# A change to a kernel

A Trainium2 kernel in raw Bass. Each change is traced through the code before it is run; then its result is given, and at the end why.

## The inputs

From the reference program:

~~~python
D_MODEL = 1024
BATCH = 1
SEQ = 512
DEPTH = 1
MIX_WIDTH = D_MODEL
ATTN_WIDTH = D_MODEL // 2
GDN_WIDTH = MIX_WIDTH - ATTN_WIDTH
DIFF_HEAD_DIM = 128
DIFF_QK_DIM = DIFF_HEAD_DIM // 2
DIFF_HEADS = ATTN_WIDTH // DIFF_HEAD_DIM
ATTN_BLOCK = 128
GDN_HEAD_DIM = 128
GDN_HEADS = GDN_WIDTH // GDN_HEAD_DIM
CONV_WIDTH = 4
GDN_CHUNK = 64
IN_COLS = 3 * ATTN_WIDTH + 4 * GDN_WIDTH + 2 * GDN_HEADS
N_KEYS = 128
N_EXPERTS = N_KEYS * N_KEYS
PEER_HEADS = 8
PEER_TOPK = 16
PEER_KEY_DIM = 256
PEER_HALF = PEER_KEY_DIM // 2
PEER_BLOCK = 128
MOD_CHUNKS = 6
NORM_EPS = 1e-6
NEG_INF = -1e30
kernel_name = "hymba_diffattn_gdn_peer_layer"
_drawn_inputs = setup_inputs
def setup_inputs(seed: int = 0) -> dict:
    key = jax.random.key(seed)
    ks = jax.random.split(key, 24)
    D = D_MODEL
    def nrm(k, shape, scale):
        return jax.random.normal(k, shape, jnp.float32) * scale
    dt = jnp.exp(jax.random.uniform(ks[10], (DEPTH, GDN_HEADS), jnp.float32,
                                    minval=math.log(1e-3), maxval=math.log(1e-1)))
    return {
        "x": nrm(ks[0], (BATCH, SEQ, D), 1.0),
        "c": nrm(ks[1], (BATCH, D), 1.0),
        "w_mod": nrm(ks[2], (DEPTH, D, MOD_CHUNKS * D), 0.5 * D ** -0.5),
        "b_mod": nrm(ks[3], (DEPTH, MOD_CHUNKS * D), 0.01),
        "pre_mix_gain": 1.0 + nrm(ks[4], (DEPTH, D), 0.02),
        "post_mix_gain": 1.0 + nrm(ks[5], (DEPTH, D), 0.02),
        "pre_ffn_gain": 1.0 + nrm(ks[6], (DEPTH, D), 0.02),
        "post_ffn_gain": 1.0 + nrm(ks[7], (DEPTH, D), 0.02),
        "w_in": nrm(ks[8], (DEPTH, D, IN_COLS), D ** -0.5),
        "conv_w": nrm(ks[9], (DEPTH, CONV_WIDTH, 3 * GDN_WIDTH), CONV_WIDTH ** -0.5),
        "a_log": jnp.log(jax.random.uniform(ks[11], (DEPTH, GDN_HEADS), jnp.float32,
                                             minval=1.0, maxval=16.0)),
        "dt_bias": dt + jnp.log(-jnp.expm1(-dt)),
        "lambda_q1": nrm(ks[12], (DEPTH, DIFF_QK_DIM), 0.1),
        "lambda_k1": nrm(ks[13], (DEPTH, DIFF_QK_DIM), 0.1),
        "lambda_q2": nrm(ks[14], (DEPTH, DIFF_QK_DIM), 0.1),
        "lambda_k2": nrm(ks[15], (DEPTH, DIFF_QK_DIM), 0.1),
        "attn_norm_gain": 1.0 + nrm(ks[16], (DEPTH, DIFF_HEAD_DIM), 0.02),
        "gdn_norm_gain": 1.0 + nrm(ks[17], (DEPTH, GDN_HEAD_DIM), 0.02),
        "w_out": nrm(ks[18], (DEPTH, MIX_WIDTH, D), MIX_WIDTH ** -0.5),
        "w_query": nrm(ks[19], (DEPTH, D, PEER_HEADS * PEER_KEY_DIM), D ** -0.5),
        "sub_keys": nrm(ks[20], (DEPTH, PEER_HEADS, 2, N_KEYS, PEER_HALF), PEER_HALF ** -0.5),
        "expert_down": nrm(ks[21], (DEPTH, N_EXPERTS, D), D ** -0.5),
        "expert_up": nrm(ks[22], (DEPTH, N_EXPERTS, D), D ** -0.5),
    }
def setup_inputs(seed=0):
    import zlib
    import numpy as np
    out = dict(_drawn_inputs(seed))
    spreads = {}
    factors = {'post_ffn_gain': 8.0, 'lambda_q2': 4.591, 'gdn_norm_gain': 3.018}
    for name, (base, spread) in spreads.items():
        noise = np.random.default_rng([zlib.crc32(name.encode()), seed]).standard_normal(out[name].shape)
        drawn = base * np.exp(spread * noise) if base else spread * noise
        out[name] = __import__('jax').numpy.asarray(drawn.astype(out[name].dtype))
    for name, factor in factors.items():
        out[name] = (out[name] * factor).astype(out[name].dtype)
    return out
~~~

## The kernel

This version passes the check below. Parts that the changes do not touch are left out, as marked.

~~~python
import math
from contextlib import ExitStack
import concourse.bass as bass
from concourse import mybir
F32 = mybir.dt.float32
F32R = mybir.dt.float32r
BF16 = mybir.dt.bfloat16
I32 = mybir.dt.int32
U32 = mybir.dt.uint32
ALU = mybir.AluOpType
ACT = mybir.ActivationFunctionType
AX_X = mybir.AxisListType.X
P = 128
D = 1024
SEQ = 512
KD = D // P
NB = SEQ // P
H = 4
HD = 128
QK = 64
CH = 64
# ... lines 22 to 24 left out
LOWEST = -3.4e38
LAMBDA_INIT = 0.8 - 0.6 * math.exp(0.0)
PH = 8
TOPK = 16
N_TILES = 128
T_VA, T_Z, T_KQ, T_GDN, T_OUT, T_QUERY = 0, 4, 8, 16, 28, 36
SLOT0 = T_KQ + 2
N_MOD = 48
T_DOWN = 52
T_UP = T_DOWN + N_TILES
# ... lines 35 to 53 stand in the diff
def build(nc, x, c, mod_tiles, mod_bias_col, gain_cols, in_tiles,
# ... lines 55 to 61 stand in the diff
            return ctx.enter_context(nc.semaphore(name))
        cursor = [17408]
        def at(name, shape, dt, offset=None):
            size = 2 if dt == BF16 else 4
            for n in shape[1:]:
                size *= n
            offset = cursor[0] if offset is None else offset
            cursor[0] = offset + (size + 31) // 32 * 32
            assert cursor[0] <= 229344, (name, cursor[0])
            return nc.alloc_sbuf_tensor_at(name, shape, dt, offset=offset)
        ident = at("ident", [P, P], F32)
# ... lines 73 to 76 left out
        small = at("small", [P, 64], F32)
        iota16 = at("iota16", [P, TOPK], BF16)
        iotaN = at("iotaN", [P, P], F32)
        gate_m_at = cursor[0]
        gate_m = at("gate_m", [P, D], F32)
        gate_f = at("gate_f", [P, D], F32)
        raw = at("raw", [P, RAW, D], F32)
        whi = at("whi", [P, SPLIT, D], F32R)
        wlo = at("wlo", [P, SPLIT, D], F32R)
# ... lines 86 to 88 left out
        phase = cursor[0]
# ... lines 90 to 98 left out
        kq = cursor[0]
# ... lines 100 to 158 left out
        ROW_BANK = [0, 2, 3, 1]
# ... lines 160 to 166 left out
        alog4 = gsm[:, 208:212]
        dt4 = gsm[:, 212:216]
# ... lines 169 to 183 stand in the diff
        best = at("best", [P, PH, TOPK], F32)
        pos = at("pos", [P, P], U32)
        posi = at("posi", [P, P], U32)
# ... lines 187 to 220 stand in the diff
        s_used = sem("split_used")
        s_x = sem("x_landed")
# ... lines 223 to 261 left out
        s_sc = sem("attn_scores")
# ... lines 263 to 318 left out
        s_qT = sem("query_copied")
        s_qs = sem("key_scores")
        s_S = sem("key_scores_copied")
        s_act = sem("gelu_done")
# ... lines 323 to 337 stand in the diff
        s_chi = sem("coef_hi")
        s_clo = sem("coef_lo")
        s_x1l = sem("x1_landed")
        s_idx = sem("sparse_picks_ready")
        s_asp = [sem(f"picked_acts_landed{i}") for i in range(2)]
        s_csp = sem("picked_coefs_ready")
        s_rowl = [sem(f"picked_row_pair_landed{i}") for i in range(ROWS // 2)]
# ... lines 345 to 356 left out
        def _(sp):
            dq = sp.dma_start
# ... lines 359 to 373 left out
            def load_raw(n, src):
                if n >= RAW:
                    sp.wait_ge(s_lo, n - RAW + 1)
                dq(raw[:, n % RAW, :], src).then_inc(s_raw[n % RAW], 16)
# ... lines 378 to 381 left out
            for dst, src in [(mrow[:, 0:48], conv_col),
# ... lines 383 to 386 left out
                dq(dst, src).then_inc(s_hc, 16)
            for n in range(4, T_OUT):
# ... lines 389 to 395 stand in the diff
                dq(xn[:, b, :], x[b]).then_inc(s_xr, 16)
            for n in range(4):
                load_raw(T_QUERY + n, query_tiles[n])
            for b in range(NB):
                sp.wait_ge(s_x1[b], 1)
                dq(x1_dram[b], xn[:, b, :]).then_inc(s_x1o, 16)
            sp.wait_ge(s_hlo, 2 * KD)
            sp.wait_ge(s_x1o, 16 * NB)
            dq(keys[:], keys_t).then_inc(s_key, 16)
            for n in range(4, 16):
# ... lines 406 to 412 stand in the diff
                        sp.wait_ge(s_act, t + 1)
                        dq(act_dram[t], aout[:, j % 2, :]).then_inc(s_ast[j % 2], 16)
# ... lines 415 to 457 stand in the diff
            sp.wait_ge(s_out, 16 * NB)
        @block.gpsimd
        def _(pool):
# ... lines 461 to 466 left out
            g.iota(rel[:], pattern=[[-1, 512]], base=384, channel_multiplier=1,
                   allow_small_or_imprecise_dtypes=True)
            g.iota(iota16[:], pattern=[[1, TOPK]], base=0, channel_multiplier=0,
# ... lines 470 to 476 stand in the diff
                            pattern=[[-1, P]], channel_multiplier=1).then_inc(s_pool, 1)
            def lo(n, j):
                pool.wait_ge(s_hi, n + 1)
                g.tensor_tensor(wlo[:, j % SPLIT, :], raw[:, j % RAW, :],
                                whi[:, j % SPLIT, :].bitcast(F32), ALU.subtract).then_inc(s_lo, 1)
            def lows(t0, t1):
# ... lines 483 to 503 stand in the diff
                g.drain()
                g.tensor_tensor(by_head(QKT[:, t, :]), by_head(QKT[:, t, :]), mask4(M_U),
# ... lines 506 to 538 left out
            lows(T_OUT, T_QUERY)
            pool.wait_ge(s_xr, 16 * NB)
# ... lines 541 to 557 stand in the diff
                for k in range(q * APICK, (q + 1) * APICK):
                    g.indirect_dma_start(
                        out=asp[:, k:k + 1], out_offset=None, in_=act_cells,
                        in_offset=bass.IndirectOffsetOnAxis(ap=idx_act[:, k:k + 1], axis=0)
                    ).then_inc(s_asp[q % 2], 16)
            def gather_rows(q):
                for k in range(q * APICK, (q + 1) * APICK):
                    if k >= ROWS:
                        pool.wait_ge(s_axpy, k - ROWS + 1)
                    g.indirect_dma_start(
                        out=rows[:, k % ROWS, :], out_offset=None, in_=expert_rows,
# ... lines 569 to 582 stand in the diff
                g.tensor_tensor(yo[:, b, :], yo[:, b, :], x1[:, b, :], ALU.add).then_inc(s_yo[b], 1)
        @block.scalar
        def _(act):
# ... lines 586 to 591 stand in the diff
            act.wait_ge(s_crow, 16)
            sc.activation(c_row[:], c_row[:], ACT.Silu).then_inc(s_cc, 1)
            act.wait_ge(s_x, 16 * NB)
            for b in range(NB):
                sc.activation(qkvT[:, 0:2, :], xn[:, b, :].rearrange("p (a n) -> p a n", a=2),
                              ACT.Square, accum_out=ssq[:, b:b + 1]).then_inc(s_ssq, 1)
# ... lines 598 to 788 left out
            def x1_square(b):
                act.wait_ge(s_x1[b], 1)
                sc.activation(osq[:, b * D:(b + 1) * D], xn[:, b, :], ACT.Square,
                              accum_out=ssq[:, b:b + 1]).then_inc(s_ssq, 1)
# ... lines 793 to 809 left out
            for n in range(16):
                act.wait_ge(s_used, T_QUERY + n + 1)
                if n >= 2:
# ... lines 813 to 875 stand in the diff
                    last = sc.activation(yo[:, b, w], ysp[:, w] if b == NG else bank[2 * b + half][:],
                                         ACT.Square, accum_out=ssq2[:, 2 * b + half:2 * b + half + 1])
# ... lines 878 to 892 left out
        @block.tensor
        def _(pe):
# ... lines 895 to 901 stand in the diff
                    w = slice(k * P, (k + 1) * P)
                    mm(out_bank[:], whi[:, slot, w], act_hi[:, k, :], start=(k == 0), stop=False)
                    mm(out_bank[:], whi[:, slot, w], act_lo[:, k, :], start=False, stop=False)
                    last = mm(out_bank[:], wlo[:, slot, w], act_hi[:, k, :], start=False,
                              stop=(k == KD - 1))
                last.then_inc(s_used, 1)
# ... lines 908 to 1217 left out
            for n in range(17):
                if n < 16:
                    split_wait(T_QUERY + n)
                    if n >= 4:
                        pe.wait_ge(s_qT, n - 3)
# ... lines 1223 to 1283 stand in the diff
                for j in range(4):
                    up_tile(i * 4 + j, j, False, False)
            for t in range(N_TILES - 4, N_TILES):
                up_tile(t, t % 4, False, t == N_TILES - 1)
        @block.vector
        def _(dve):
            v = nc.vector
            tt, ts, stt = v.tensor_tensor, v.tensor_scalar, v.scalar_tensor_tensor
# ... lines 1292 to 1647 left out
            for k in range(0, KD, 2):
# ... lines 1649 to 1651 left out
                ts(hfl2[:, (k + 1) % 4, :], bank[4 + (k + 1) % 4][:], acol[:, 1, k + 1:k + 2], bcol[:, 1, k + 1:k + 2],
                   ALU.mult, ALU.add).then_inc(s_hfo, 1)
                low(1, k, hfl2)
                low(1, k + 1, hfl2)
            dve.wait_ge(s_x1o, 16 * NB)
            for n in range(16):
# ... lines 1658 to 1719 stand in the diff
                for m, (op, arg) in enumerate([(ALU.logical_shift_right, 4), (ALU.bitwise_and, 15)]):
                    ts(posi[:], pos[:], arg, None, op)
                    v.drain()
                    v.tensor_copy(posf[:], posi[:])
# ... lines 1724 to 1797 stand in the diff
                    w = slice(k, k + APICK)
                    dve.wait_ge(s_asp[q % 2], 16 * APICK * (q // 2 + 1))
                    tt(csp[:, w], asp[:, w], gsp[:, w], ALU.mult).then_inc(s_csp, 1)
                v.drain()
                dve.wait_ge(s_rowl[k % ROWS // 2], 32 * (k // ROWS + 1))
                c = csp[:, k:k + 1]
                if k == 0:
                    ts(ysp[:], rows[:, 0, :], c, None, ALU.mult).then_inc(s_axpy, 1)
# ... lines 1806 to 1828 stand in the diff
                added += 1
            def out_mean(n):
# ... lines 1831 to 1898 left out
        "out_tiles": natural_tiles(a["w_out"][0]),
        "query_tiles": column_tiles(a["w_query"][0]),
        "keys_t": a["sub_keys"][0].reshape(2 * PH, P, P).transpose(2, 0, 1),
        "expert_tiles": np.concatenate([down, up]),
# ... lines 1903 to 1913 left out
~~~

## The check

Each version is built for the chip and then run in the instruction-level simulator with its race detector on. The run must end, and the outputs must be finite and agree with the reference within bounds. A version can fail by a data race, a semaphore race, a deadlock, NaN or inf, wrong values, a read of memory that it has not written, or a refusal by the build. The simulator fills memory that was never written with NaN and refuses most reads of bytes that still belong to an earlier tile.

## Change 1, to the kernel above

~~~diff
--- before.py
+++ after.py
@@ -35,19 +35,19 @@
 T_ALL = T_UP + N_TILES
 RAW = 4
 SPLIT = 2
-AHEAD = RAW + 1
-LEAD, BUILD, REST = 12, 16, (16, 12, 12)
-START = [LEAD + b * BUILD + sum(REST[:b]) for b in range(NB)]
+AHEAD = RAW + 2
+WSLOT = 4
+BEST = [9 + 24 * b for b in range(NB)]
 NG = NB - 1
 TD = NG * P
 ROWS = 8
 PICKS = PH * TOPK
 APICK = 8
-STORE = 8
-RING = 2
+MGROUP = 32
+DOWN_BANK = (6, 7, 4, 5)
+CELLS = N_TILES * P * TD
+SGROUP = 8
 FINISH = (3, 0, 1, 2)
-OH = 4
-TOK4 = 4
 def mod_order(m):
     half, r = divmod(m, 24)
     return (3 * half + r % 2, r // 2) if r < 16 else (3 * half + 2, r - 16)
@@ -55,7 +55,8 @@
           ba_w, conv_col, a_log, dt_bias, lambdas, head_gain_cols, out_tiles, query_tiles, keys_t,
           expert_tiles, out):
     act_dram = nc.dram_tensor("act_scratch", (N_TILES, P, SEQ), F32).ap()
-    gate_dram = nc.dram_tensor("gate_scratch", (N_TILES, P, TD), F32).ap()
+    gate_flat = nc.dram_tensor("gate_scratch", (CELLS + NG * P * PICKS,), F32).ap()
+    gate_dram = gate_flat[0:CELLS].rearrange("(n p t) -> n p t", n=N_TILES, p=P)
     x1_dram = nc.dram_tensor("x1_scratch", (NB, P, D), F32).ap()
     with ExitStack() as ctx:
         def sem(name):
@@ -169,15 +170,17 @@
         bank = [ctx.enter_context(nc.psum_tensor(f"bank{i}", [P, 512], F32)) for i in range(8)]
         cursor[0] = phase
         S = at("S", [P, NB, 2 * PH, P], F32)
-        stage = at("stage", [P, P, P], F32)
-        keys = at("keys", [P, 2 * PH, P], F32, cursor[0] - P * P * 4)
+        keys = at("keys", [P, 2 * PH, P], F32)
         qTs = at("qTs", [P, 2, SEQ], F32)
         hfl2 = at("hfl2", [P, 4, SEQ], F32)
-        cursor[0] = phase + (32 + 64) * 1024
+        zeros = at("zeros", [P, NB * SEQ], F32, kq)
+        cursor[0] = phase + 64 * 1024
+        whi4 = at("whi4", [P, WSLOT, D], F32R)
+        wlo4 = at("wlo4", [P, WSLOT, D], F32R)
+        late = cursor[0]
         aout = at("aout", [P, 2, SEQ], F32)
-        cand_at = cursor[0]
         cand = at("cand", [P, PH, 256], F32)
-        cursor[0] = cand_at + OH * TOK4 * 2 * P * 4
+        match = at("match", [P, PH, TOPK, TOPK], BF16)
         top = at("top", [P, 2 * PH, TOPK], F32)
         topi = at("topi", [P, 2 * PH, TOPK], U32)
         topf = at("topf", [P, 2 * PH, TOPK], BF16)
@@ -187,34 +190,30 @@
         posf = at("posf", [P, P], BF16)
         pick = at("pick", [P, 3, P], F32)
         gsum = at("gsum", [P, 2 * PH], F32)
-        pickT = at("pickT", [P, 4, P], F32)
-        gTh = at("gTh", [P, P], F32R)
-        ohJ = at("ohJ", [P, OH, TOK4 * P], F32R)
-        ohI = at("ohI", [P, OH * TOK4, 2, P], F32R, cand_at)
-        match = at("match", [P, PH, TOPK, TOPK], BF16, cand_at + PH * 256 * 4)
-        def ohE(b, slot):
-            return S[:, b, slot * TOK4:(slot + 1) * TOK4, :]
-        glo = at("glo", [P, RING * TOK4, P], F32, gate_m_at)
+        esp = at("esp", [P, P], F32)
+        first_u = at("first_u", [P, P], U32)
+        first_f = at("first_f", [P, P], F32)
+        cell = at("cell", [P, P], F32)
+        spare = at("spare", [P, P], F32)
+        idx_cell = at("idx_cell", [P, NG, P], U32)
+        merged = at("merged", [P, NG, P], F32)
         cursor[0] = phase
         a_in = at("a_in", [P, RAW, TD], F32)
         g_in = at("g_in", [P, RAW, TD], F32)
-        cursor[0] = phase + 16 * 1024
-        coef = at("coef", [P, 2, TD], F32)
-        chi = at("chi", [P, 2, TD], F32R)
-        clo = at("clo", [P, 2, TD], F32R)
-        cursor[0] = phase + 28 * 1024
-        x1 = at("x1", [P, NB, D], F32)
-        yo = at("yo", [P, NB, D], F32)
-        ysp = at("ysp", [P, D], F32)
-        rows = at("rows", [P, ROWS, D], F32)
-        picked_at = cursor[0] + 29 * 1024
-        esp = at("esp", [P, P], F32, picked_at)
+        coef = at("coef", [P, WSLOT, TD], F32)
+        chi = at("chi", [P, WSLOT, TD], F32R)
+        clo = at("clo", [P, WSLOT, TD], F32R)
         idx_row = at("idx_row", [P, P], U32)
         idx_act = at("idx_act", [P, P], U32)
         gsp = at("gsp", [P, P], F32)
         asp = at("asp", [P, P], F32)
+        assert cursor[0] <= phase + 32 * 1024
+        rows = at("rows", [P, ROWS, D], F32, phase + 32 * 1024)
+        x1 = at("x1", [P, NB, D], F32, late)
+        yo = at("yo", [P, NB, D], F32)
+        ysp = at("ysp", [P, D], F32)
         csp = at("csp", [P, P], F32)
-        tokcol = small[:, 60:61]
+        tokcol = small[:, 60:64]
         s_raw = [sem(f"raw_landed{i}") for i in range(RAW)]
         s_hi = sem("split_hi_ready")
         s_lo = sem("split_lo_ready")
@@ -323,15 +322,10 @@
         s_ast = [sem(f"act_stored{i}") for i in range(2)]
         s_best = sem("topk_best")
         s_gexp = sem("topk_exp")
-        s_pick = sem("picks_ready")
-        s_pkT = sem("picks_transposed")
-        s_pkc = sem("picks_copied")
-        s_oh = sem("onehots_ready")
-        s_ohl = sem("onehots_low_ready")
-        s_gp = sem("gate_products")
-        s_glo = sem("gate_products_low_copied")
-        s_gev = sem("gates_staged")
-        s_gst = sem("gates_stored")
+        s_zm = sem("zeros_made")
+        s_zst = sem("gate_cells_zeroed")
+        s_mrg = sem("merged_gates_ready")
+        s_sct = [sem(f"gate_groups_scattered{i}") for i in range(2)]
         s_ain, AIN0 = s_modl[0:4], 16 * 10
         s_gin, GIN0 = s_modl[4:8], 16 * 2
         s_cf = sem("coef_ready")
@@ -389,7 +383,13 @@
                 load_raw(n, in_tiles[n])
                 for m in range(2 * n + 8, min(2 * n + 10, N_MOD)):
                     load_mod(m)
-            for n in range(8):
+            for n in range(4):
+                load_raw(T_OUT + n, out_tiles[n])
+            gate_cells = gate_flat[0:CELLS].rearrange("(p q) -> p q", p=P)
+            sp.wait_ge(s_zm, 1)
+            for q in range(TD * P // (NB * SEQ)):
+                dq(gate_cells[:, q * NB * SEQ:(q + 1) * NB * SEQ], zeros[:]).then_inc(s_zst, 16)
+            for n in range(4, 8):
                 load_raw(T_OUT + n, out_tiles[n])
             sp.wait_ge(s_on, NB)
             for b in range(NB):
@@ -406,7 +406,7 @@
                 load_raw(T_QUERY + n, query_tiles[n])
             for n in range(AHEAD):
                 load_raw(T_DOWN + n, expert_tiles[n])
-            def down_tiles(t0, count, gates_of=None):
+            def down_tiles(t0, count):
                 with sp.Fori(0, count // 4) as i:
                     for j in range(4):
                         t = i * 4 + (t0 + j)
@@ -415,43 +415,38 @@
                         sp.wait_ge(s_lo, t + (T_DOWN + AHEAD - RAW + 1))
                         slot = (T_DOWN + AHEAD + j) % RAW
                         dq(raw[:, slot, :], expert_tiles[t + AHEAD]).then_inc(s_raw[slot], 16)
-                        if gates_of is not None:
-                            e = i * 64 + j * 16
-                            dq(gate_dram[bass.ds(e, 16), :, gates_of * P:(gates_of + 1) * P]
-                               .rearrange("i j t -> j i t"), stage[:, bass.ds(e, 16), :]).then_inc(s_gst, 16)
-            down_tiles(0, LEAD)
-            for b in range(NG):
-                down_tiles(START[b], BUILD)
-                lead = 0 if b == NG - 1 else REST[b] - STORE
-                if lead:
-                    down_tiles(START[b] + BUILD, lead)
-                sp.wait_ge(s_gev, RING + 32 * (b + 1))
-                down_tiles(START[b] + BUILD + lead, STORE, b)
-            done = START[b] + BUILD + STORE
-            sp.wait_ge(s_gst, 16 * STORE * NG)
+            def gates_in(t, j):
+                dq(a_in[:, j, :], act_dram[t, :, 0:TD]).then_inc(s_ain[j], 16)
+                dq(g_in[:, j, :], gate_dram[t]).then_inc(s_gin[j], 16)
+            down_tiles(0, N_TILES - 4)
+            sp.wait_ge(s_idx, 1)
             for r in range(2):
-                sp.wait_ge(s_ast[r], 16 * (done // 2))
+                sp.wait_ge(s_sct[r], 8 * PICKS * NG)
+            for r in range(2):
+                sp.wait_ge(s_ast[r], 16 * 4)
             for r in range(RAW):
-                dq(a_in[:, r, :], act_dram[r, :, 0:TD]).then_inc(s_ain[r], 16)
-                dq(g_in[:, r, :], gate_dram[r]).then_inc(s_gin[r], 16)
-            down_tiles(done, N_TILES - done)
+                gates_in(r, r)
+            down_tiles(N_TILES - 4, 4)
             for r in range(2):
                 sp.wait_ge(s_ast[r], 16 * (N_TILES // 2))
+            def up_tile(t, j, raw_more, gates_more):
+                slot = (T_UP + AHEAD + j) % RAW
+                if raw_more:
+                    sp.wait_ge(s_lo, t + (T_UP + AHEAD - RAW + 1))
+                    dq(raw[:, slot, :], expert_tiles[t + (N_TILES + AHEAD)]).then_inc(s_raw[slot], 16)
+                if gates_more:
+                    sp.wait_ge(s_cf, t + RAW)
+                    gates_in(t + 2 * RAW - 1, (j + RAW - 1) % RAW)
+            for r in range(RAW - 1):
+                sp.wait_ge(s_cf, r + 1)
+                gates_in(r + RAW, r)
+            with sp.Fori(0, N_TILES // 4 - 2) as i:
+                for j in range(4):
+                    up_tile(i * 4 + j, j, True, True)
             for b in range(NB):
                 dq(x1[:, b, :], x1_dram[b]).then_inc(s_x1l, 16)
-            def up_tile(t, j, more):
-                slot = (T_UP + AHEAD + j) % RAW
-                if more:
-                    sp.wait_ge(s_lo, t + (T_UP + AHEAD - RAW + 1))
-                    dq(raw[:, slot, :], expert_tiles[t + (N_TILES + AHEAD)]).then_inc(s_raw[slot], 16)
-                sp.wait_ge(s_cf, t + 1)
-                dq(a_in[:, j, :], act_dram[t + RAW, :, 0:TD]).then_inc(s_ain[j], 16)
-                dq(g_in[:, j, :], gate_dram[t + RAW]).then_inc(s_gin[j], 16)
-            with sp.Fori(0, N_TILES // 4 - 2) as i:
-                for j in range(4):
-                    up_tile(i * 4 + j, j, True)
-            for t in range(N_TILES - 8, N_TILES - 4):
-                up_tile(t, t % 4, t + AHEAD < N_TILES)
+            for t in range(N_TILES - 8, N_TILES):
+                up_tile(t, t % 4, t + AHEAD < N_TILES, t + 2 * RAW - 1 < N_TILES)
             for b in FINISH:
                 sp.wait_ge(s_yo[b], 1)
                 dq(out[b], yo[:, b, :]).then_inc(s_out, 16)
@@ -470,7 +465,7 @@
                    allow_small_or_imprecise_dtypes=True)
             g.iota(iotaN[:], pattern=[[1, P]], base=0, channel_multiplier=0,
                    allow_small_or_imprecise_dtypes=True)
-            g.iota(tokcol, pattern=[[0, 1]], base=NG * P, channel_multiplier=1,
+            g.iota(tokcol, pattern=[[P, NB]], base=0, channel_multiplier=1,
                    allow_small_or_imprecise_dtypes=True)
             g.drain()
             g.affine_select(out=ident[:], in_=ident[:], compare_op=ALU.not_equal, fill=1.0, base=0,
@@ -483,21 +478,11 @@
                 with pool.Fori(0, (t1 - t0) // RAW) as i:
                     for j in range(RAW):
                         lo(i * RAW + (t0 + j), t0 + j)
-            def lows_and_onehots(t0, b):
-                with pool.Fori(0, BUILD // RAW) as i:
-                    for j in range(RAW):
-                        lo(i * RAW + (t0 + j), t0 + j)
-                        for r in range(2):
-                            slot = 2 * j + r
-                            pool.wait_ge(s_oh, i * 8 + (32 * b + slot + 1))
-                            tok = bass.ds(i * 32 + slot * TOK4, TOK4)
-                            g.tensor_tensor(ohI[:, slot % OH * TOK4:(slot % OH + 1) * TOK4, 1, :],
-                                            ohE(b, slot % OH),
-                                            pickT[:, 3, tok].unsqueeze(2).to_broadcast([P, TOK4, P]),
-                                            ALU.mult).then_inc(s_ohl, 1)
             def by_head(ap):
                 return ap.rearrange("p (h n) -> p h n", h=H)
             lows(0, T_OUT)
+            pool.wait_ge(s_sc, H * NB)
+            g.memset(zeros[:], 0.0).then_inc(s_zm, 1)
             for t in range(0, NB, 2):
                 pool.wait_ge(s_arg, t + 1)
                 g.tensor_tensor(by_head(LM[:, t, :]), by_head(QKT[:, t, :]), mask4(M_INCL), ALU.mult)
@@ -541,17 +526,26 @@
             for b in (0, 2):
                 pool.wait_ge(s_yg, b // 2 + 1)
                 g.tensor_tensor(xn[:, b, :], xn[:, b, :], xs2[:, b, :], ALU.add).then_inc(s_x1[b], 1)
-            first = T_DOWN + LEAD
-            lows(T_QUERY, first)
-            lo(first, first)
-            for b in range(NG):
-                t = T_DOWN + START[b] + 1
-                lows_and_onehots(t, b)
-                lows(t + BUILD, t + BUILD + REST[b])
-            lows(T_DOWN + START[NG] + 1, T_UP + 1)
-            lo(T_UP + 1, T_UP + 1)
+            lows(T_QUERY, T_DOWN)
+            for n in range(T_DOWN, T_DOWN + 2):
+                pool.wait_ge(s_hi, n + 1)
+                g.tensor_tensor(wlo4[:, n % WSLOT, :], raw[:, n % RAW, :],
+                                whi4[:, n % WSLOT, :].bitcast(F32), ALU.subtract).then_inc(s_lo, 1)
             act_cells = act_dram.rearrange("n p s -> (n p s)").unsqueeze(1)
             expert_rows = expert_tiles.rearrange("n p d -> (n p) d")
+            gate_cells = gate_flat.unsqueeze(1)
+            pool.wait_ge(s_zst, 16 * TD * P // (NB * SEQ))
+            for b in range(NG):
+                for k in range(PICKS):
+                    if k % MGROUP == 0:
+                        pool.wait_ge(s_mrg, (b * PICKS + k) // MGROUP + 1)
+                    q = (b * PICKS + k) // SGROUP
+                    if k % SGROUP == 0 and q >= 2:
+                        pool.wait_ge(s_sct[q % 2], 16 * SGROUP * (q // 2))
+                    g.indirect_dma_start(
+                        out=gate_cells,
+                        out_offset=bass.IndirectOffsetOnAxis(ap=idx_cell[:, b, k:k + 1], axis=0),
+                        in_=merged[:, b, k:k + 1], in_offset=None).then_inc(s_sct[q % 2], 16)
             def gather_acts(q):
                 if q >= 2:
                     pool.wait_ge(s_csp, q - 1)
@@ -569,14 +563,13 @@
                         in_offset=bass.IndirectOffsetOnAxis(ap=idx_row[:, k:k + 1], axis=0)
                     ).then_inc(s_rowl[k % ROWS // 2], 16)
             pool.wait_ge(s_idx, 1)
-            pool.wait_ge(s_gst, 16 * STORE * NG)
+            gather_rows(0)
             for r in range(2):
                 pool.wait_ge(s_ast[r], 16 * (N_TILES // 2))
-            for q in range(PICKS // APICK):
+            gather_acts(0)
+            for q in range(1, PICKS // APICK):
                 gather_acts(q)
-                if q >= 1:
-                    gather_rows(q - 1)
-            gather_rows(PICKS // APICK - 1)
+                gather_rows(q)
             pool.wait_ge(s_x1l, 16 * NB)
             for b in (0, 2):
                 pool.wait_ge(s_ygf, b // 2 + 1)
@@ -586,6 +579,9 @@
             sc = nc.scalar
             def hi(n):
                 raw_wait(act, n)
+                if n >= T_DOWN:
+                    sc.copy(whi4[:, n % WSLOT, :], raw[:, n % RAW, :]).then_inc(s_hi, 1)
+                    return
                 if n >= SPLIT:
                     act.wait_ge(s_used, n - SPLIT + 1)
                 sc.copy(whi[:, n % SPLIT, :], raw[:, n % RAW, :]).then_inc(s_hi, 1)
@@ -813,63 +809,53 @@
                     act.wait_ge(s_qs, n - 1)
                 sc.copy(qTs[:, n % 2, :], bank[n % 4][:]).then_inc(s_qT, 1)
                 hi(T_QUERY + n + 2)
-            def down_tiles(t0, count, b=None, first=0):
-                def one(i, j, unguarded=False):
-                    t = i * 4 + (t0 + j)
-                    act.wait_ge(s_used, t + (T_DOWN + 1))
-                    slot = (T_DOWN + 2 + j) % RAW
-                    act.wait_ge(s_raw[slot], i * 16 + 16 * ((T_DOWN + 2 + t0 + j) // RAW + 1))
-                    sc.copy(whi[:, j % SPLIT, :], raw[:, slot, :]).then_inc(s_hi, 1)
-                    if j >= 2 or not unguarded:
-                        act.wait_ge(s_ast[j % 2], i * 32 + 16 * ((t0 + j) // 2))
-                    sc.activation(aout[:, j % 2, :], bank[j][:], ACT.Gelu).then_inc(s_act, 1)
-                    if b is not None:
-                        for r in range(2):
-                            act.wait_ge(s_gp, i * 8 + (32 * b + 2 * j + r + 1))
-                            for u2 in range(2):
-                                k = r * TOK4 + 2 * u2
-                                last = sc.copy(glo[:, k:k + 2, :],
-                                               bank[4 + 2 * r + u2][:].rearrange(
-                                                   "p (t c i) -> p t c i", t=2, c=2)[:, :, 1, :])
-                            last.then_inc(s_glo, 1)
-                if first:
+            def hi_of_down(i, j, t0):
+                n = T_DOWN + 3 + t0 + j
+                act.wait_ge(s_raw[n % RAW], i * 16 + 16 * (n // RAW + 1))
+                sc.copy(whi4[:, n % WSLOT, :], raw[:, n % RAW, :]).then_inc(s_hi, 1)
+            def gelu_of(i, j, t0, guarded=True):
+                act.wait_ge(s_used, i * 4 + (T_DOWN + t0 + j + 1))
+                if guarded:
+                    act.wait_ge(s_ast[j % 2], i * 32 + 16 * ((t0 + j) // 2))
+                sc.activation(aout[:, j % 2, :], bank[DOWN_BANK[j]][:], ACT.Gelu).then_inc(s_act, 1)
+            def down_tiles(t0, count):
+                with act.Fori(0, count // 4) as i:
                     for j in range(4):
-                        one(0, j, True)
-                with act.Fori(first, count // 4) as i:
-                    for j in range(4):
-                        one(i, j)
+                        hi_of_down(i, j, t0)
+                        gelu_of(i, j, t0)
             def picked_exp(b):
                 act.wait_ge(s_best, b + 1)
                 sc.activation(pick[:, 2, :], best[:].rearrange("p h k -> p (h k)"),
                               ACT.Exp).then_inc(s_gexp, 1)
-            down_tiles(0, LEAD - 4, first=1)
-            picked_exp(0)
-            down_tiles(LEAD - 4, 4)
-            for b in range(NG):
-                down_tiles(START[b], BUILD, b)
-                down_tiles(START[b] + BUILD, REST[b] - 4)
-                picked_exp(b + 1)
-                down_tiles(START[b + 1] - 4, 4)
-            down_tiles(START[NG], N_TILES - START[NG])
-            def round_coef(t, j, reused):
+            hi(T_DOWN + 2)
+            for j in range(4):
+                hi_of_down(0, j, 0)
+                gelu_of(0, j, 0, j >= 2)
+            at_tile = 4
+            for b in range(NB):
+                down_tiles(at_tile, BEST[b] - 1 - at_tile)
+                at_tile = BEST[b] - 1
+                picked_exp(b)
+            down_tiles(at_tile, N_TILES - 4 - at_tile)
+            def round_coef(t, j):
                 act.wait_ge(s_cf, t + 1)
-                if reused:
-                    act.wait_ge(s_used, t + (T_UP - 1))
-                sc.copy(chi[:, j % 2, :], coef[:, j % 2, :]).then_inc(s_chi, 1)
-            def hi_ahead(t, j):
-                slot = (T_UP + 2 + j) % RAW
-                act.wait_ge(s_raw[slot], (t - j) * 4 + 16 * ((T_UP + 2 + j) // RAW + 1))
-                act.wait_ge(s_used, t + (T_UP + 1))
-                sc.copy(whi[:, j % SPLIT, :], raw[:, slot, :]).then_inc(s_hi, 1)
-            round_coef(0, 0, False)
-            round_coef(1, 1, False)
+                sc.copy(chi[:, j % WSLOT, :], coef[:, j % WSLOT, :]).then_inc(s_chi, 1)
+            for j in range(4):
+                hi_of_down(0, j, N_TILES - 4)
+                gelu_of(0, j, N_TILES - 4)
+                if j >= 1:
+                    round_coef(j - 1, j - 1)
+            def up_ahead(t, i, j, more):
+                if more:
+                    act.wait_ge(s_used, t + T_UP)
+                    round_coef(t + 3, j + 3)
+                    n = T_UP + 3 + j
+                    act.wait_ge(s_raw[n % RAW], i * 16 + 16 * (n // RAW + 1))
+                    sc.copy(whi4[:, n % WSLOT, :], raw[:, n % RAW, :]).then_inc(s_hi, 1)
             with act.Fori(0, N_TILES // 4 - 1) as i:
                 for j in range(4):
-                    round_coef(i * 4 + (j + 2), j, True)
-                    hi_ahead(i * 4 + j, j)
-            for t in range(N_TILES - 4, N_TILES - 2):
-                round_coef(t + 2, t % 4, True)
-                hi_ahead(t, t % 4)
+                    up_ahead(i * 4 + j, i, j, True)
+            up_ahead(N_TILES - 4, N_TILES // 4 - 1, 0, True)
             def out_square(b):
                 for half in range(2):
                     w = slice(half * 512, (half + 1) * 512)
@@ -895,7 +881,7 @@
             mm = nc.tensor.matmul
             def split_wait(n):
                 pe.wait_ge(s_lo, n + 1)
-            def column_tile(slot, out_bank, h_low=None):
+            def column_tile(slot, out_bank, h_low=None, whi=whi, wlo=wlo):
                 for k in range(KD):
                     if h_low is not None:
                         pe.wait_ge(s_hlo, h_low + k + 1)
@@ -1223,61 +1209,38 @@
                     column_tile(n % SPLIT, bank[n % 4], KD if n == 0 else None)
                 if n >= 1:
                     key_scores(n - 1)
-            pe.wait_ge(s_qT, 16)
-            pe.wait_ge(s_S, 16)
-            def gate_group(q, slot):
-                pe.wait_ge(s_ohl, q + 1)
-                pe.wait_ge(s_gev, q + 1)
-                for tk in range(TOK4):
-                    o = bank[4 + 2 * (slot % 2) + tk // 2][:, (tk % 2) * 2 * P:(tk % 2 + 1) * 2 * P]
-                    last = mm(o, ohJ[:, slot % OH, tk * P:(tk + 1) * P], ohI[:, slot % OH * TOK4 + tk, :, :],
-                              start=True, stop=True)
-                last.then_inc(s_gp, 1)
-            def down_tiles(t0, count, b=None, first=0):
-                def one(i, j, free):
-                    t = i * 4 + (t0 + j)
-                    pe.wait_ge(s_lo, t + (T_DOWN + 1))
-                    if free:
-                        pe.wait_ge(s_act, t - 3)
-                    column_tile(j % SPLIT, bank[j])
-                    if b is not None:
-                        for r in range(2):
-                            gate_group(i * 8 + (32 * b + 2 * j + r), 2 * j + r)
-                if first:
-                    for j in range(4):
-                        one(0, j, False)
-                with pe.Fori(first, count // 4) as i:
-                    for j in range(4):
-                        one(i, j, True)
-            down_tiles(0, LEAD, first=1)
-            for b in range(NG):
-                pe.wait_ge(s_pick, b + 1)
-                pe.wait_ge(s_gev, RING + 32 * b)
-                for v in range(3):
-                    last = nc.tensor.transpose(bank[7][:, v * P:(v + 1) * P], pick[:, v, :], ident[:])
-                last.then_inc(s_pkT, 1)
-                down_tiles(START[b], BUILD, b)
-                down_tiles(START[b] + BUILD, REST[b])
-            down_tiles(START[NG], N_TILES - START[NG])
+            def down_tile(i, j, free):
+                t = i * 4 + j
+                pe.wait_ge(s_lo, t + (T_DOWN + 1))
+                if free:
+                    pe.wait_ge(s_act, t - 3)
+                column_tile(j, bank[DOWN_BANK[j]], None, whi4, wlo4)
+            for j in range(4):
+                if DOWN_BANK[j] == 4:
+                    pe.wait_ge(s_S, 16)
+                down_tile(0, j, False)
+            with pe.Fori(1, N_TILES // 4) as i:
+                for j in range(4):
+                    down_tile(i, j, True)
             def up_tile(t, j, start, stop):
                 pe.wait_ge(s_lo, t + (T_UP + 1))
                 pe.wait_ge(s_clo, t + 1)
                 for b in range(NG):
                     a = blk(b)
+                    if start and b == 2:
+                        pe.wait_ge(s_act, N_TILES)
                     for half in range(2):
                         w = slice(half * 512, (half + 1) * 512)
                         o = bank[2 * b + half][:]
-                        mm(o, chi[:, j % 2, a], whi[:, j % SPLIT, w], start=start, stop=False,
+                        mm(o, chi[:, j % WSLOT, a], whi4[:, j % WSLOT, w], start=start, stop=False,
                            skip_group_check=True)
-                        mm(o, chi[:, j % 2, a], wlo[:, j % SPLIT, w], start=False, stop=False,
+                        mm(o, chi[:, j % WSLOT, a], wlo4[:, j % WSLOT, w], start=False, stop=False,
                            skip_group_check=True)
-                        last = mm(o, clo[:, j % 2, a], whi[:, j % SPLIT, w], start=False, stop=stop,
+                        last = mm(o, clo[:, j % WSLOT, a], whi4[:, j % WSLOT, w], start=False, stop=stop,
                                   skip_group_check=True)
                     if stop and b < NG - 1:
                         last.then_inc(s_yb, 1)
                 last.then_inc(s_used, 1)
-            pe.wait_ge(s_act, N_TILES)
-            pe.wait_ge(s_gev, RING + 32 * NG)
             for t in range(4):
                 up_tile(t, t, t == 0, False)
             with pe.Fori(1, N_TILES // 4 - 1) as i:
@@ -1658,62 +1621,93 @@
                 dve.wait_ge(s_qs, n + 1)
                 v.tensor_copy(S[:, :, n, :], bank[4 + n % 2][:].rearrange("p (b n) -> p b n", b=NB)
                               ).then_inc(s_S, 1)
-            def top16(lists):
-                for vals, _, src in lists:
-                    v.max(vals[:, 0:8], src)
-                v.drain()
-                for vals, idx, src in lists:
-                    v.max_index(idx[:, 0:8], vals[:, 0:8], src)
-                v.drain()
-                for vals, _, src in lists:
-                    v.match_replace(out=src, in_to_replace=vals[:, 0:8], in_values=src, imm_value=LOWEST)
-                v.drain()
-                for vals, _, src in lists:
-                    v.max(vals[:, 8:16], src)
-                v.drain()
-                for vals, idx, src in lists:
-                    v.max_index(idx[:, 8:16], vals[:, 8:16], src)
-            def staged(q0, tok):
-                dve.wait_ge(s_glo, q0 + 2)
-                for s in range(2):
-                    for u2 in range(2):
-                        ps = bank[4 + 2 * s + u2][:].rearrange("p (t c i) -> p t c i", t=2, c=2)
-                        first = tok + (s * TOK4 + u2 * 2)
-                        last = tt(stage[:, :, bass.ds(first, 2)].rearrange("p i t -> p t i"),
-                                  ps[:, :, 0, :],
-                                  glo[:, s * TOK4 + 2 * u2:s * TOK4 + 2 * u2 + 2, :], ALU.add)
-                    last.then_inc(s_gev, 1)
+            split = [T_DOWN + 2]
+            def splits(count):
+                for _ in range(count):
+                    n = split[0]
+                    dve.wait_ge(s_hi, n + 1)
+                    tt(wlo4[:, n % WSLOT, :], raw[:, n % RAW, :], whi4[:, n % WSLOT, :].bitcast(F32),
+                       ALU.subtract).then_inc(s_lo, 1)
+                    split[0] += 1
+            def top16(lists, between):
+                half = len(lists) // 2
+                def maxima(part, w):
+                    for vals, _, src in part:
+                        v.max(vals[:, w], src)
+                def places(part, w):
+                    for vals, idx, src in part:
+                        v.max_index(idx[:, w], vals[:, w], src)
+                def struck(part):
+                    for vals, _, src in part:
+                        v.match_replace(out=src, in_to_replace=vals[:, 0:8], in_values=src,
+                                        imm_value=LOWEST)
+                first, second = slice(0, 8), slice(8, 16)
+                maxima(lists, first)
+                splits(between[0])
+                v.drain()
+                places(lists[:half], first)
+                splits(between[1])
+                places(lists[half:], first)
+                splits(between[2])
+                v.drain()
+                struck(lists[:half])
+                splits(between[3])
+                struck(lists[half:])
+                splits(between[4])
+                v.drain()
+                maxima(lists, second)
+                splits(between[5])
+                v.drain()
+                places(lists[:half], second)
+                splits(between[6])
+                places(lists[half:], second)
+                splits(between[7])
             def sparse_picks():
-                stt(out=esp[:], in0=pick[:, 0, :], scalar=float(P), in1=pick[:, 1, :],
-                    op0=ALU.mult, op1=ALU.add)
-                v.drain()
-                v.tensor_copy(gsp[:], pick[:, 2, :])
                 ts(idx_row[:], esp[:], float(N_TILES * P), None, ALU.add)
-                ts(idx_act[:], esp[:], float(SEQ), tokcol, ALU.mult, ALU.add).then_inc(s_idx, 1)
+                ts(idx_act[:], esp[:], float(SEQ), tokcol[:, NG:NB], ALU.mult, ALU.add)
+                v.tensor_copy(gsp[:], pick[:, 2, :]).then_inc(s_idx, 1)
+            def merge(b):
+                for k in range(0, PICKS, 8):
+                    v.max_index(first_u[:, k:k + 8], esp[:, k:k + 8], esp[:])
+                ts(cell[:], esp[:], float(TD), tokcol[:, b:b + 1], ALU.mult, ALU.add)
+                ts(spare[:], iotaN[:], float(P), tokcol[:, b:b + 1], ALU.mult, ALU.add)
+                v.drain()
+                v.tensor_copy(first_f[:], first_u[:])
+                stt(out=spare[:], in0=spare[:], scalar=float(CELLS + b * P * (PICKS - 1)), in1=cell[:],
+                    op0=ALU.add, op1=ALU.subtract)
+                v.drain()
+                tt(first_f[:], first_f[:], iotaN[:], ALU.not_equal)
+                v.drain()
+                tt(spare[:], spare[:], first_f[:], ALU.mult)
+                v.drain()
+                tt(idx_cell[:, b, :], cell[:], spare[:], ALU.add)
+                junk = cand[:].rearrange("p h n -> p (h n)").rearrange("p (k n) -> p k n", n=P)
+                for k in range(PICKS):
+                    if k % 16 == 0:
+                        v.drain()
+                    last = stt(out=junk[:, k % 16, :], in0=esp[:], scalar=esp[:, k:k + 1], in1=pick[:, 2, :],
+                               op0=ALU.is_equal, op1=ALU.mult, accum_out=merged[:, b, k:k + 1])
+                    if k % MGROUP == MGROUP - 1:
+                        last.then_inc(s_mrg, 1)
+                    if k % 16 == 15:
+                        splits(1)
             def retrieve(b):
                 lists = [(top[:, n, :], topi[:, n, :], S[:, b, n, :]) for n in range(2 * PH)]
-                top16(lists[0:1])
-                if b >= 1:
-                    staged(32 * b - 4, 28 * TOK4)
-                top16(lists[1:8])
-                if b >= 1:
-                    staged(32 * b - 2, 30 * TOK4)
-                top16(lists[8:])
+                top16(lists, (1, 1, 0, 1, 0, 1, 1, 0))
                 v.drain()
                 v.tensor_copy(topf[:], topi[:])
                 for h in range(PH):
                     tt(cand[:, h, :].rearrange("p (a c) -> p a c", a=TOPK),
                        top[:, 2 * h, :].unsqueeze(2).to_broadcast([P, TOPK, TOPK]),
                        top[:, 2 * h + 1, :].unsqueeze(1).to_broadcast([P, TOPK, TOPK]), ALU.add)
-                v.drain()
-                if b >= 1:
-                    dve.wait_ge(s_gexp, b)
-                top16([(best[:, h, :], pos[:, h * TOPK:(h + 1) * TOPK], cand[:, h, :]) for h in range(PH)])
+                splits(1)
+                v.drain()
+                top16([(best[:, h, :], pos[:, h * TOPK:(h + 1) * TOPK], cand[:, h, :]) for h in range(PH)],
+                      (0, 0, 1, 0, 0, 0, 1, 0) if b == 0 else (1, 0, 1, 0, 1, 0, 1, 0))
                 v.drain()
                 v.tensor_copy(gsum[:, 0:PH], best[:, :, 0])
-                if b >= 1:
-                    dve.wait_ge(s_pkT, b)
-                v.drain()
+                v.drain()
+                assert split[0] == T_DOWN + BEST[b] + 1, (b, split[0] - T_DOWN)
                 tt(best[:], best[:], gsum[:, 0:PH].unsqueeze(2).to_broadcast([P, PH, TOPK]),
                    ALU.subtract).then_inc(s_best, 1)
                 flat = match[:].rearrange("p h k a -> p (h k) a")
@@ -1724,74 +1718,44 @@
                     v.drain()
                     tt(flat, posf[:].unsqueeze(2).to_broadcast([P, P, TOPK]),
                        iota16[:].unsqueeze(1).to_broadcast([P, P, TOPK]), ALU.is_equal)
+                    splits(1)
                     v.drain()
                     half = topf[:].rearrange("p (h c) k -> p h c k", c=2)[:, :, m, :]
                     tt(match[:], match[:], half.unsqueeze(2).to_broadcast([P, PH, TOPK, TOPK]), ALU.mult)
+                    splits(1)
                     v.drain()
                     v.tensor_reduce(pick[:, m, :], flat, AX_X, ALU.add)
+                v.drain()
+                stt(out=esp[:], in0=pick[:, 0, :], scalar=float(P), in1=pick[:, 1, :],
+                    op0=ALU.mult, op1=ALU.add)
+                splits(1)
                 dve.wait_ge(s_gexp, b + 1)
                 g3 = pick[:, 2, :].rearrange("p (h k) -> p h k", h=PH)
                 v.tensor_reduce(gsum[:, PH:2 * PH], g3, AX_X, ALU.add)
                 v.drain()
                 v.reciprocal(gsum[:, PH:2 * PH], gsum[:, PH:2 * PH])
                 v.drain()
-                last = tt(g3, g3, gsum[:, PH:2 * PH].unsqueeze(2).to_broadcast([P, PH, TOPK]), ALU.mult)
-                if b == NG:
+                tt(g3, g3, gsum[:, PH:2 * PH].unsqueeze(2).to_broadcast([P, PH, TOPK]), ALU.mult)
+                splits(1)
+                v.drain()
+                if b < NG:
+                    merge(b)
+                else:
                     sparse_picks()
-                    return
-                last.then_inc(s_pick, 1)
-                dve.wait_ge(s_pkT, b + 1)
-                v.tensor_copy(pickT[:, 0:2, :], bank[7][:, 0:2 * P].rearrange("p (a n) -> p a n", a=2))
-                v.tensor_copy(gTh[:], bank[7][:, 2 * P:3 * P])
-                v.drain()
-                tt(pickT[:, 3, :], bank[7][:, 2 * P:3 * P], gTh[:].bitcast(F32), ALU.subtract)
-                v.tensor_copy(pickT[:, 2, :], gTh[:].bitcast(F32)).then_inc(s_pkc, 1)
-                v.drain()
-            def onehots(b):
-                def one(i, r, free):
-                    if free:
-                        staged(i * OH + (32 * b + r - OH), i * (OH * TOK4) + (r - OH) * TOK4)
-                    def spread(row, s):
-                        tok = bass.ds(i * (OH * TOK4) + (r + s) * TOK4, TOK4)
-                        return pickT[:, row, tok].unsqueeze(2).to_broadcast([P, TOK4, P])
-                    lane = iotaN[:].unsqueeze(1).to_broadcast([P, TOK4, P])
-                    def by_tok(ap):
-                        return ap.rearrange("p (t n) -> p t n", t=TOK4)
-                    for s in range(2):
-                        tt(ohE(b, r + s), lane, spread(0, s), ALU.is_equal)
-                    for s in range(2):
-                        tt(by_tok(ohJ[:, r + s, :]), lane, spread(1, s), ALU.is_equal)
-                    v.drain()
-                    for s in range(2):
-                        tt(ohI[:, (r + s) * TOK4:(r + s + 1) * TOK4, 0, :], ohE(b, r + s), spread(2, s),
-                           ALU.mult).then_inc(s_oh, 1)
-                v.drain()
-                for r in range(0, OH, 2):
-                    one(0, r, False)
-                if b >= 1:
-                    dve.wait_ge(s_gst, 16 * STORE * b)
-                with dve.Fori(1, 32 // OH) as i:
-                    for r in range(0, OH, 2):
-                        one(i, r, True)
-            dve.sem_inc(s_gev, RING)
+            dve.wait_ge(s_lo, T_DOWN + 2)
             v.drain()
-            for b in range(NG):
+            for b in range(NB):
                 retrieve(b)
-                onehots(b)
-            retrieve(NG)
+            splits(T_UP - split[0])
             def coef_of(t):
                 j = t % RAW
                 dve.wait_ge(s_ain[j], AIN0 + 16 * (t // RAW + 1))
                 dve.wait_ge(s_gin[j], GIN0 + 16 * (t // RAW + 1))
-                tt(coef[:, t % 2, :], a_in[:, j, :], g_in[:, j, :], ALU.mult).then_inc(s_cf, 1)
+                tt(coef[:, t % WSLOT, :], a_in[:, j, :], g_in[:, j, :], ALU.mult).then_inc(s_cf, 1)
             def clo_of(t):
                 dve.wait_ge(s_chi, t + 1)
-                tt(clo[:, t % 2, :], coef[:, t % 2, :], chi[:, t % 2, :].bitcast(F32),
+                tt(clo[:, t % WSLOT, :], coef[:, t % WSLOT, :], chi[:, t % WSLOT, :].bitcast(F32),
                    ALU.subtract).then_inc(s_clo, 1)
-            def lo_of(n):
-                dve.wait_ge(s_hi, n + 1)
-                tt(wlo[:, n % SPLIT, :], raw[:, n % RAW, :], whi[:, n % SPLIT, :].bitcast(F32),
-                   ALU.subtract).then_inc(s_lo, 1)
             def add_row(k):
                 q = k // APICK
                 if k % APICK == 0:
@@ -1806,23 +1770,21 @@
                 else:
                     stt(out=ysp[:], in0=rows[:, k % ROWS, :], scalar=c, in1=ysp[:], op0=ALU.mult,
                         op1=ALU.add).then_inc(s_axpy, 1)
-            for t in range(2):
+            for t in range(4):
                 coef_of(t)
-                v.drain()
+            v.drain()
+            for t in range(3):
+                splits(1)
                 clo_of(t)
-            coef_of(2)
-            dve.wait_ge(s_lo, T_UP + 2)
             added = 0
-            for t in range(N_TILES - 2):
-                clo_of(t + 2)
-                if t == 0:
-                    dve.wait_ge(s_gst, 16 * STORE * NG)
-                while added < min(PICKS, (t - 8) * 11 // 10):
+            for t in range(N_TILES - 3):
+                clo_of(t + 3)
+                while added < min(PICKS, (t - 4) * 11 // 10):
                     add_row(added)
                     added += 1
-                lo_of(T_UP + 2 + t)
-                if t + 3 < N_TILES:
-                    coef_of(t + 3)
+                splits(1)
+                if t + 4 < N_TILES:
+                    coef_of(t + 4)
                 v.drain()
             while added < PICKS:
                 add_row(added)
~~~

### Trace

1. Hunks in order.
   - Constants: `AHEAD` 6, `WSLOT`, `BEST`, `DOWN_BANK`, `CELLS`.
   - `gate_scratch` becomes flat, with `NG*P*PICKS` spare cells.
   - SBUF layout: `zeros` at `kq`; `whi4`/`wlo4` at phase+64K; `keys`, `qTs`, `hfl2`, `rows`, `x1`, `yo` move; `tokcol` gets 4 columns.
   - Semaphores: `s_zm`, `s_zst`, `s_mrg`, `s_sct` replace the one-hot set.
   - Sync: zero stores, down loop, gate prefetch.
   - Pool: memset, scatters, gather order.
   - Scalar: `hi` into `whi4`, gelu, exp placement, `round_coef`.
   - PE: banks 6,7,4,5; one-hots gone.
   - Vector: splits interleaved, `merge` added.

2. SBUF, relative to phase.
   - `S` 0-32K, `keys` 32-40K, `qTs` 40-44K, `hfl2` 44-52K.
   - `whi4` 64-80K, `wlo4` 80-96K, `aout` 96-100K, `cand` 100-108K, `match` 108-112K, then 11.3K more, to 123.3K.
   - Late view: five 6K buffers and four 512 B ones make 30720+2048 = 32768, so `assert cursor[0] <= phase + 32 * 1024` holds with equality.
   - `rows` 32-64K ends where `whi4` starts. `x1` 96-112K, `yo` 112-128K, `ysp` to 132K, `csp` to 132.5K.
   - The old top of these later views was `ohJ`, at 132.3125K. Growth of these views is 192 bytes. The base before phase includes left-out lines, so the limit cannot be totalled.

3. Can late buffers hit live ones?
   - `idx_row`..`asp` sit at 30-32K in `S[3]`, written after the last `top16` on the same queue, with drains between.
   - `a_in`, `g_in` load after `sp.wait_ge(s_idx, 1)`.
   - `x1` covers `aout`, `cand`, `match`: the full `s_ast` wait and `s_idx` precede it on sync.
   - `idx_cell` and `merged` lie under `yo`; the `s_sct` wait precedes the gates that feed every `yo`. These close.

4. Raw ring. Tile n = T_DOWN+t+6 waits `s_lo >= T_DOWN+t+3`, that is tile n-4 split. For the initial n = T_DOWN+5 it needs T_DOWN+2, which Pool's two `wlo4` splits supply. The vector engine starts after `dve.wait_ge(s_lo, T_DOWN + 2)`, so the two incrementers never interleave.

5. `whi4` slot reuse. Does scalar overwrite a slot PE still reads? `hi_of_down` for tile m+3 follows gelu of m-1, which waited `s_used >= T_DOWN+m`, so tile m-1, the same slot, is done. `wlo4` follows through `s_hi`. In the up phase `up_ahead(t)` waits `s_used >= T_UP+t` before writing T_UP+3+t over T_UP+t-1, and before `chi` slot t+3. `clo` follows `s_chi`.
   The last call, t=124, covers tile 127.

6. Split counts. Start 2. b=0: 5+1+2 gives 10 = BEST[0]+1. Then 4+1+1+8 gives 24; b=1: +10 = 34; b=2: 58; b=3: 82. The assertion holds each time. Then 88, and `splits(T_UP - split[0])` does 40.
   Scalar counts 4, 24, 24, 24, 44 are multiples of four.

7. Exp handshake. Scalar stops for `s_best` after gelu 7, with hi through tile 10; vector needs hi of tile 9 before `s_best`. Scalar then runs exp and goes on, so the five splits before `s_gexp` (tiles 10-14) can be fed. No cycle.

8. Handover at tiles 124-127.
   - Sync blocks on `s_idx` and `s_sct` after iteration 123. Raw through T_UP+1 is already requested, so vector reaches T_UP without it. Each `s_sct` receives 24 groups of 128 = 3072 = 8*PICKS*NG.
   - Scalar j=1 does hi T_UP, gelu 125, `round_coef(0)`. Vector has done `coef_of(0..3)`, since `gates_in(r, r)` precedes the last four stores. Vector then splits T_UP and does `clo_of(0)`.
   - T_UP+2 loads at sync iteration 124, waiting only on `s_lo` T_DOWN+127. Iterations 126 and 127 wait for T_UP+1 and T_UP+2, made by vector's first two splits there.
   - PE's `s_act >= 128` waits for gelu 127, which needs the store of 125. The chain ends.

9. Up phase.
   - Sync primes gates 4..6 into slots 0..2, then t loads t+7 into slot (j+3)%4 after `s_cf >= t+4`; t=120 loads 127. Raw runs to t=121.
   - `coef_of(t+4)` follows `clo_of(t)` and its `s_chi`.
   - Gather: acts(1) precedes rows(1), whose first wait needs `s_axpy` 1, fed by acts(0) and rows(0). Pairs land without a cycle.

10. PSUM. Down banks 4,5 wait `s_S` 16; 6 was read by scalar and 7 by vector before the query stage that PE waited for. Up banks 4,5 wait `s_act`; 0-3 held query tiles, and PE waits `s_qT` per tile in the printed query loop; the tail of `key_scores` is left out. The removed one-hot waits have no remaining printed user.

11. `merge` indices. cell = esp*384 + b*128 + p, matching (n,p,t). Spare becomes CELLS + b*16384 + k*128 + p, at most 6,340,607, below both the size 6,340,608 and 2^24, where the Trainium skill's Vector engine page places the end of exact integers. So destinations in spare are distinct.
   Could two picks both count as first? Each `max_index` takes eight picks of one head, and pairs within a head differ, so repeats lie in other groups and find the earlier place. First picks store the full sum; repeats go to spare.

12. `merge` hazards. Drains separate every write and read. `junk` holds 16x128 = 2048 = `cand`, reused after a drain. `accum_out` yields the sum, and `s_mrg` fires per 32. Pool waits `(b*128+k)//32+1`. The accumulate operator of that call is the builder's default, not shown.

13. Scatter versus zeros. 24 stores of 2048 columns fill 49152 per row; Pool waits 16*24 = 384 before scattering. Two groups of one parity never overlap. The Trainium skill's DMA page demands unique indices in one DMA: 128 tokens differ. Across DMAs first cells differ too.

14. `zeros` at `kq`. Memset follows `s_sc >= 16`; `s_zst`, which counts the stores that read `zeros`, is waited for only by Pool, late. Does something write `kq` meanwhile? The value of `kq`, its neighbours and who increments `s_sc` are left out, as are the occupants of `hfl2`'s new place. No printed line shows a conflict, nor closes it.

15. Forecast: no printed line fails. The riskiest new access is `whi4`/`wlo4` reuse across engines, closed by `act.wait_ge(s_used, i * 4 + (T_DOWN + t0 + j + 1))`. If it fails, a race on `zeros` or the moved `hfl2` comes first, then space. A pass is expected.

Verdict before the run: it passes the check (chance of passing: 66 in 100).

### Result

The version passed the check. It also gave the right result on a Trainium2 chip.

## Why change 1 passed

A near version failed with a semaphore race:

~~~text
SemaphoreRace: Pool (I-923) waits for semaphore $225 gates_scattered0 >= 128, which can be met by Pool (I-826) (incremented it to 16), Pool (I-829) (incremented it to 32), Pool (I-832) (incremented it to 48), Pool (I-835) (incremented it to 64), Pool (I-838) (incremented it to 80), Pool (I-841) (incremented it to 96), Pool (I-844) (incremented it to 112), Pool (I-847) (incremented it to 128) and also by Pool (I-898) (incremented it to 400), Pool (I-901) (incremented it to 416), Pool (I-904) (incremented it to 432), Pool (I-907) (incremented it to 448), Pool (I-910) (incremented it to 464), Pool (I-913) (incremented it to 480), Pool (I-916) (incremented it to 496), Pool (I-919) (incremented i [cut]
~~~

From that version to this one:

~~~diff
--- before.py
+++ after.py
@@ -47,5 +47,5 @@
 DOWN_BANK = (6, 7, 4, 5)
 CELLS = N_TILES * P * TD
-FLIGHT = 32
+SGROUP = 8
 FINISH = (3, 0, 1, 2)
 def mod_order(m):
@@ -326,5 +326,5 @@
         s_zst = sem("gate_cells_zeroed")
         s_mrg = sem("merged_gates_ready")
-        s_sct = [sem(f"gates_scattered{b}") for b in range(NG)]
+        s_sct = [sem(f"gate_groups_scattered{i}") for i in range(2)]
         s_ain, AIN0 = s_modl[0:4], 16 * 10
         s_gin, GIN0 = s_modl[4:8], 16 * 2
@@ -421,6 +421,6 @@
             down_tiles(0, N_TILES - 4)
             sp.wait_ge(s_idx, 1)
-            for b in range(NG):
-                sp.wait_ge(s_sct[b], 16 * PICKS)
+            for r in range(2):
+                sp.wait_ge(s_sct[r], 8 * PICKS * NG)
             for r in range(2):
                 sp.wait_ge(s_ast[r], 16 * 4)
@@ -540,10 +540,11 @@
                     if k % MGROUP == 0:
                         pool.wait_ge(s_mrg, (b * PICKS + k) // MGROUP + 1)
-                    if k % 8 == 0 and k >= FLIGHT:
-                        pool.wait_ge(s_sct[b], 16 * (k - FLIGHT + 8))
+                    q = (b * PICKS + k) // SGROUP
+                    if k % SGROUP == 0 and q >= 2:
+                        pool.wait_ge(s_sct[q % 2], 16 * SGROUP * (q // 2))
                     g.indirect_dma_start(
                         out=gate_cells,
                         out_offset=bass.IndirectOffsetOnAxis(ap=idx_cell[:, b, k:k + 1], axis=0),
-                        in_=merged[:, b, k:k + 1], in_offset=None).then_inc(s_sct[b], 16)
+                        in_=merged[:, b, k:k + 1], in_offset=None).then_inc(s_sct[q % 2], 16)
             def gather_acts(q):
                 if q >= 2:
~~~

The place easiest to break is the throttle on Pool's scatters. It holds by `pool.wait_ge(s_sct[q % 2], 16 * SGROUP * (q // 2))`, with groups of eight alternating between two semaphores.

At q = 2 the wait is `s_sct[0]` >= 128. Only group 0 has incremented it, eight times 16, so 128 means all eight landed. At q = 47, the last, it is `s_sct[1]` >= 2944, the whole of 23 earlier odd groups. No later group of that parity is issued before the wait passes.

The near version had one semaphore per block and `pool.wait_ge(s_sct[b], 16 * (k - FLIGHT + 8))`. At k = 32 that is 128 with 32 scatters issued, worth 512. The message says 128 can be met by increments to 16 through 128 (the first eight) and also by those to 400 and up (from the 25th scatter).

The rule is in the message and in the Trainium skill's DMA page: in-flight DMAs sharing a semaphore can fill a wait meant for an earlier one. The closing sync wait, `8 * PICKS * NG` = 3072, equals 24 groups of 128 per semaphore, so it needs every scatter.

The trace in hindsight. The forecast was right. Step 13 decided it with "Two groups of one parity never overlap", though it did not quote the throttle's wait; step 8 recounted 3072 correctly. Step 15 ranked `whi4`/`wlo4` reuse as riskiest, while the near version broke at the scatter throttle. These details of the trace were false, none of which changes the forecast. Steps 1, 14 and 15 take `keys`, `qTs` and `hfl2` as moved, but the old `keys` offset `cursor[0] - P * P * 4` is also phase+32K, so all three keep their places. Step 8 says that the load of T_UP+2 waits only on `s_lo`, but sync iteration 124 first passes `sp.wait_ge(s_act, t + 1)`. Step 3 says that the gates feed every `yo`, but block `NG` takes its values from `ysp`; `idx_cell` and `merged` lie only under block 2. Step 3 also puts `asp` on the vector queue, but Pool's gathers write it, after `s_idx`. Steps 2, 10 and 14 rested on left-out lines: the SBUF base, the tail of `key_scores`, and who uses `kq`. The pass settles these for the checker. Step 12 left the accumulate operator open, and step 11 assumed that `max_index` finds the earliest place; the correct output on the simulator and chip supports the sum for these inputs and only agrees with the earliest place, since repeats all hold the full sum.

To carry over. When a change throttles a stream of DMAs by a semaphore, check at each partial wait that every increment on that semaphore that the value does not count is ordered after the wait or after the increments that it counts; alternate semaphores between groups if later DMAs in flight are ordered after neither.
